# A change to a kernel

A Trainium2 kernel in Tile. Each change is traced through the code before it is run; then its result is given, and at the end why.

## The inputs

From the reference program:

~~~python
D_MODEL = 1024
BATCH = 1
SEQ = 512
DEPTH = 1
N_HEADS_ATTN = 8
HEAD_DIM = 64
V_DIM = 2 * HEAD_DIM
QK_WIDTH = N_HEADS_ATTN * 2 * HEAD_DIM
ATTN_WIDTH = N_HEADS_ATTN * V_DIM
Q_BLOCK = 128
N_BUCKETS = 32
MAX_DISTANCE = 128
CONV_WIDTH = D_MODEL
CONV_K = 3
IN_SPLITS = (QK_WIDTH, 2 * QK_WIDTH, 2 * QK_WIDTH + ATTN_WIDTH,
             2 * QK_WIDTH + ATTN_WIDTH + CONV_WIDTH,
             2 * QK_WIDTH + ATTN_WIDTH + 2 * CONV_WIDTH,
             2 * QK_WIDTH + ATTN_WIDTH + 3 * CONV_WIDTH,
             2 * QK_WIDTH + ATTN_WIDTH + 3 * CONV_WIDTH + D_MODEL)
IN_COLS = 2 * QK_WIDTH + ATTN_WIDTH + 3 * CONV_WIDTH + 2 * D_MODEL
N_GROUPS = 4
EXPERTS_PER_GROUP = 8
N_EXPERTS = N_GROUPS * EXPERTS_PER_GROUP
TOP_K_IN_GROUP = 2
D_EXPERT = 512
EXPERT_BLOCK = 128
LN_EPS = 1e-5
DN_ALPHA = (2 * DEPTH) ** 0.25
DN_BETA = (8 * DEPTH) ** -0.25
kernel_name = "hybrid_diffattn_shortconv_hmoe_deepnorm"
_drawn_inputs = setup_inputs
def setup_inputs(seed: int = 0) -> dict:
    key = jax.random.key(seed)
    ks = jax.random.split(key, 24)
    def nrm(k, shape, scale):
        return jax.random.normal(k, shape, jnp.float32) * scale
    L, D = DEPTH, D_MODEL
    return {
        "x": nrm(ks[0], (BATCH, SEQ, D), 1.0),
        "ln0_g": 1.0 + nrm(ks[1], (D,), 0.02),
        "ln0_b": nrm(ks[2], (D,), 0.02),
        "rel_table": nrm(ks[3], (N_BUCKETS, N_HEADS_ATTN), 0.5),
        "w_in": nrm(ks[4], (L, D, IN_COLS), D ** -0.5),
        "gate_b": nrm(ks[5], (L, 2, D), 0.1),
        "lam_vecs": nrm(ks[6], (L, 4, HEAD_DIM), 0.1),
        "subln_g": 1.0 + nrm(ks[7], (L, V_DIM), 0.02),
        "w_attn_proj": nrm(ks[8], (L, ATTN_WIDTH, D), ATTN_WIDTH ** -0.5),
        "conv_w": nrm(ks[9], (L, CONV_K, CONV_WIDTH), CONV_K ** -0.5),
        "w_conv_proj": nrm(ks[10], (L, CONV_WIDTH, D), CONV_WIDTH ** -0.5),
        "w_out": nrm(ks[11], (L, D, D), D ** -0.5 * DN_BETA),
        "ln1_g": 1.0 + nrm(ks[12], (L, D), 0.02),
        "ln1_b": nrm(ks[13], (L, D), 0.02),
        "w_rg": nrm(ks[14], (L, D, N_GROUPS), D ** -0.5),
        "b_rg": nrm(ks[15], (L, N_GROUPS), 0.01),
        "w_re": nrm(ks[16], (L, D, N_EXPERTS), D ** -0.5),
        "b_re": nrm(ks[17], (L, N_EXPERTS), 0.01),
        "w1": nrm(ks[18], (L, N_EXPERTS, D, D_EXPERT), D ** -0.5),
        "w3": nrm(ks[19], (L, N_EXPERTS, D, D_EXPERT), D ** -0.5),
        "w2": nrm(ks[20], (L, N_EXPERTS, D_EXPERT, D), D_EXPERT ** -0.5 * DN_BETA),
        "ln2_g": 1.0 + nrm(ks[21], (L, D), 0.02),
        "ln2_b": nrm(ks[22], (L, D), 0.02),
    }
def setup_inputs(seed=0):
    import zlib
    import numpy as np
    out = dict(_drawn_inputs(seed))
    spreads = {}
    factors = {'gate_b': 3.258,
     'subln_g': 8.0,
     'b_rg': 192.974,
     'b_re': 21.298,
     'ln2_g': 20.432,
     'ln2_b': 21.196}
    for name, (base, spread) in spreads.items():
        noise = np.random.default_rng([zlib.crc32(name.encode()), seed]).standard_normal(out[name].shape)
        drawn = base * np.exp(spread * noise) if base else spread * noise
        out[name] = __import__('jax').numpy.asarray(drawn.astype(out[name].dtype))
    for name, factor in factors.items():
        out[name] = (out[name] * factor).astype(out[name].dtype)
    return out
~~~

## The kernel

This version passes the check below. Parts that the changes do not touch are left out, as marked.

~~~python
import math
from contextlib import nullcontext
import concourse.bass as bass
from concourse import mybir
F32 = mybir.dt.float32
F32R = mybir.dt.float32r
F16 = mybir.dt.float16
I32 = mybir.dt.int32
AF = mybir.ActivationFunctionType
ALU = mybir.AluOpType
AX = mybir.AxisListType
PSUM = bass.MemoryType.PSUM
DRAM = bass.MemoryType.DRAM
ENG = mybir.EngineType
P = 128
S = 512
D = 1024
NT = S // P
ND = D // P
# ... lines 20 to 27 left out
NE = 32
DE = 512
UP = 4096.0
def trunk(tc, a, out, dbg=None):
    nc = tc.nc
    V, A, T, G, SY = nc.vector, nc.scalar, nc.tensor, nc.gpsimd, nc.sync
# ... lines 34 to 50 left out
    def rsqrt(pool, v, n, tag, by=1.0):
# ... lines 52 to 54 left out
        first = A.activation(y[:], y[:], AF.Exp, scale=-0.5)
# ... lines 56 to 58 left out
        return y, first
# ... lines 60 to 96 left out
    def parts_of(parts):
        return (slice(0, 4), slice(4, 8)) if parts is chunks[0] else (slice(0, 8),)
# ... lines 99 to 115 left out
    for p2 in range(3):
        stream += [f"Q{2 * p2}", f"C{2 * p2}", f"V{p2 + 1}", f"Q{2 * p2 + 1}", f"C{2 * p2 + 1}", f"B{p2}"]
# ... lines 118 to 143 left out
    ps = open_pool("ps", bufs=2, space=PSUM)
# ... lines 145 to 160 left out
        V.tensor_scalar(ve, ve, EPS, None, op0=ALU.add)
# ... lines 162 to 210 left out
    with tc.manual_schedule(engines={ENG.DVE, ENG.Activation, ENG.PE}):
# ... lines 212 to 280 left out
        V.tensor_reduce(ls, lp, axis=AX.X, op=ALU.add)
# ... lines 282 to 321 left out
    def values(p2):
        if p2 == 0:
# ... lines 324 to 361 left out
        V.tensor_tensor(kl[lo], pk[lo], k0[lo].bitcast(F32), op=ALU.subtract)
        V.tensor_tensor(kl[hi], pk[hi], k1[hi].bitcast(F32), op=ALU.subtract)
        return (q0, k0, 0), (q1, k1, 64), kl
    def attention(h, v, qk, when=(4, 9)):
# ... lines 366 to 428 left out
        first, apart = when
        for i in range(NT):
            at = first + apart * i
# ... lines 432 to 434 left out
        later(first + 3 * apart + 24, normed)
# ... lines 436 to 460 left out
    vs, ys = {}, {}
    with tc.manual_schedule(engines={ENG.PE}):
        for what in stream:
# ... lines 464 to 468 left out
            elif what[0] == "C":
                ys[n] = conv(n, conv_in(chunk()))
            else:
                gate(n, ys)
# ... lines 473 to 506 left out
    ps = open_pool("psB", bufs=2, space=PSUM, reuse_waits="tile")
# ... lines 508 to 547 left out
    order = [8 * (2 * b + i) + k for k in range(8) for b in range(2) for i in range(2)]
    wsrc = []
    for e in order:
        if e == order[-2]:
            wsrc.append(None)
        v1, v3 = (a[n][0, e].rearrange("(p j) f -> p j f", p=P) for n in ("w1", "w3"))
        v2 = a["w2"][0, e].rearrange("(j p) d -> p j d", p=P)
# ... lines 555 to 558 left out
        for hf in range(2):
# ... lines 560 to 570 left out
    def load_one(k):
        if wsrc[k] is None:
# ... lines 573 to 592 left out
    ps = open_pool("psE", bufs=1, space=PSUM, reuse_waits="tile")
# ... lines 594 to 612 left out
    cmx, mxf = con2.tile([P, 3], I32, name="cmx"), con2.tile([P, 2], F32, name="mxf")
    ghl = con2.tile([P, NT, NE, 2], F32R, name="ghl")
    def router(t, f):
# ... lines 616 to 619 left out
        if f == 1:
            tiles[t]["turn"] = A.copy(hrT[:], pt[:])
# ... lines 622 to 629 left out
    def statistics(t, between=None):
# ... lines 631 to 635 left out
        if between is not None:
# ... lines 637 to 650 left out
        for hf in range(2):
            js = slice(4 * hf, 4 * hf + 4)
            A.copy(upper(t)[:, js, :], hp[:, js, :])
        for hf in range(1 if t == 3 else 2):
# ... lines 655 to 667 left out
        V.tensor_tensor(lt, plg, lt, op=ALU.add)
# ... lines 669 to 718 left out
        V.tensor_tensor(u, u, w, op=ALU.mult)
# ... lines 720 to 746 left out
    def hot16(xT, n):
        return xT[:, 4:6, :].rearrange("p j q -> p (j q)").bitcast(F16)[:, 0:NT * n * 64].rearrange(
            "p (t n q) -> p t n q", t=NT, n=n)
    def gather_part(gt, hf, n, px, t, parts=(0, 1)):
# ... lines 751 to 753 left out
    def gather_turn(xg, m, xT):
        for hf in range(2):
# ... lines 756 to 759 left out
            for jj in range(4):
                j = 4 * hf + jj
                g, b = gbT[:, 0, j:j + 1], gbT[:, 1, j:j + 1]
                if j in (0, 1, 2, 3, 7):
                    last = A.activation(xT[:, j, :m], px[:, jj, :m], AF.Identity, bias=b, scale=g)
                else:
                    turned = V.tensor_scalar(xT[:, j, :m], px[:, jj, :m], g, b, op0=ALU.mult, op1=ALU.add)
        return last, turned
    def project(c, t0, wh, wl, between=(), parts=None):
        parts = parts or ((0, range(ND)),)
        pds = [ps.tile([P, 512], F32, tag="p1", name="pd", bufs=2)[:, 0:256] for _ in {i for i, _ in parts}]
        between = dict(between)
# ... lines 772 to 788 left out
    with tc.manual_schedule(engines={ENG.PE}):
# ... lines 790 to 801 left out
    tiles = [{} for _ in range(NT)]
    px0 = [ps.tile([P, 512], F32, tag="x", name="px", bufs=2) for _ in range(2)]
    prk = ps.tile([P, 512], F32, tag="p2", name="prk")[:, 0:3 * NE].rearrange("p (t e) -> p t e", t=3)
# ... lines 805 to 820 left out
    def listed(t, out=None):
        out = before(t) if out is None else out
# ... lines 823 to 834 left out
    with tc.manual_schedule(engines={ENG.PE, ENG.Activation}):
# ... lines 836 to 848 left out
    with tc.manual_schedule(engines={ENG.PE, ENG.Activation, ENG.DVE, ENG.Pool}):
# ... lines 850 to 862 left out
        pcn = ps.tile([P, 512], F32, tag="p1", name="pcn", bufs=2)[:, 0:NE]
# ... lines 864 to 883 left out
        for hf in range(2):
# ... lines 885 to 905 left out
        first = big.tile([P, 2048], F32, tag="half", name="first")
# ... lines 907 to 958 left out
    ysbr = pE.tile([P, 2, 512], F32R, name="ysbr", bufs=1)
    xgr = pE.tile([P, D], F32, name="xgr", bufs=1)
    selr, xTr = pE.tile([P, S], F32R, name="selr", bufs=1), pE.tile([P, ND, 64], F32, name="xTr", bufs=1)
    sels = [pE.tile([P, S], F32R, name=f"sel{i}", bufs=1) for i in range(2)]
    yss = [[ysb[:, i, h] for h in range(2)] for i in range(2)]
    lhs = selr[0:NE, 0:P]
    ring += ring0
    acc = hres
    slot = cpk[:, 320:321]
    identr = con2.tile([NE, NE], F32R, name="identr")
    V.tensor_copy(identr[:], cpk[:NE, :NE])
    def up(few, xT, s0, w1, w3, tag="p1", p1=None, js=range(ND)):
        if p1 is None:
            p1 = ps.tile([P, DE], F32, tag=tag, name="p1", bufs=2)
        n = 4 if few else 2
        m, wd = P // n, 2 * DE // n
        for j in js:
            for g in range(n):
                c0 = g * wd % DE
                one = T.matmul(p1[m * g:m * g + m, 0:wd], xT[:, j, s0:s0 + m], (w1, w3)[2 * g // n][j][:, c0:c0 + wd],
                               start=j == 0, stop=j == ND - 1)
                if j == js[0] and g == 0:
                    turns["up"] = one
        return p1
    turns = {"n": 0}
    def act(p1, n):
        hh = first[0:64, 1024:1536]
        A.activation(hh[:, :n], p1[0:64, :n], AF.Silu)
        V.tensor_tensor(hh[:, :n], p1[64:128, :n], hh[:, :n], op=ALU.mult)
        return hh
    def turn(hh, n):
        ph = ps.tile([P, 4, 64], F32, tag="h", name="ph")
        turns["n"] += 1
        c0 = 1536 + 256 * (turns["n"] % 2)
        hT = first[:, c0:c0 + 256].rearrange("p (j q) -> p j q", j=4)
        for jj in range(n):
            one = T.transpose(ph[:, jj, :], hh[:, jj * P:(jj + 1) * P], ident[:64, :64])
        turns["ins"] = one, A.copy(hT[:, :n, :], ph[:, :n, :])
        return hT
    def down_products(few, hT, w2, p2, js=range(4), onto=False):
        for j in js:
            for g in range(4 if few else 2):
                if few:
                    o, l = p2[32 * g:32 * g + 32, 0:256], hT[:, j % 2, 32 * (j // 2):32 * (j // 2) + 32]
                    r = w2[j][:, 256 * g:256 * g + 256]
                else:
                    o, l, r = p2[64 * g:64 * g + 64], hT[:, j, :], w2[j][:, 512 * g:512 * g + 512]
                T.matmul(o, l, r, start=j == 0 and not onto, stop=j == 3)
    def down(hT, w2, y0, y1, gc):
        p2 = ps.tile([P, 512], F32, tag="p2", name="p2")
        down_products(False, hT, w2, p2)
        def parts():
            for y, h, l in ((y0, slice(0, 64), slice(64, 128)), (y1, slice(64, 128), slice(0, 64))):
                A.activation(y[h], p2[h], AF.Copy, scale=gc)
                V.scalar_tensor_tensor(y[l], p2[h], gc, y[h].bitcast(F32), op0=ALU.mult, op1=ALU.subtract)
        return parts
    def spread_sel(lhs, slt, sel):
        pb = ps.tile([P, S], F32, tag="c", name="pb", bufs=2)
        T.matmul(pb[:], lhs, rT[:], start=True, stop=True)
        V.tensor_scalar(sel[:], pb[:], slt, None, op0=ALU.is_equal)
    def spread(parts, piece=slice(0, 8)):
        for hf, t in [(i // NT, i % NT) for i in range(8)][piece]:
            pc = ps.tile([P, 512], F32, tag="cx"[t % 2], name="pc", bufs=2)
            for i, (sel, ys) in enumerate(parts):
                T.matmul(pc[:], sel[:, t * P:(t + 1) * P], ys[hf], start=i == 0, stop=i == len(parts) - 1)
            at = acc[:, t, hf * 512:(hf + 1) * 512]
            added = V.tensor_tensor(at, pc[:], at, op=ALU.add)
        return added
    def row_of(e):
        return bc2(identr[:, e:e + 1], [NE, P])
    def bc2(ap, shape):
        return ap.to_broadcast(shape)
    iota2 = con2.tile([P, 64], F32, name="iota2")
    slot2 = con2.tile([P, 1], F32, name="slot2")
    V.tensor_scalar(iota2[:], iota, 64.0, None, op0=ALU.add)
    V.tensor_scalar(slot2[:], slot, 64.0, None, op0=ALU.add)
    def gate_cols(gt, n, gcols, gc):
        pg = ps.tile([P, 4, 64], F32, tag="h", name="pg")
        for t in range(NT):
            T.matmul(pg[:64 * n, 0, 0:2 * n], gt[:, t, :n, :], gcols[:, t, :, :], start=t == 0, stop=t == NT - 1)
        for i in range(n):
            rows_ = slice(64 * i, 64 * i + 64)
            V.tensor_reduce(gc[rows_], pg[rows_, 0, 2 * i:2 * i + 2], axis=AX.X, op=ALU.add)
    def one_hot(place, n):
        return place[:, 0:NT * n * 64].rearrange("p (t n q) -> p t n q", t=NT, n=n)
    xTs = [xT0, first[:, 0:1024].rearrange("p (j q) -> p j q", j=ND)]
    gc0 = pE.tile([P, 1], F32, name="gc0", bufs=1)
    def word(i, engines=(ENG.PE, ENG.DVE, ENG.Activation)):
        return nc.values_load(cnt[0:1, i:i + 1], engines=list(engines), min_val=0, max_val=4 ** 8 - 1)
    with tc.manual_schedule(engines={ENG.PE}), tc.issue_after(loads0.ins):
        words3 = [word(0)]
        for _ in range(2):
            seen = ps.tile([P, DE], F32, tag="p1", name="seen", bufs=2)
            T.matmul(seen[0:1, 0:1], xTs[0][:, 3, 0:1], xTs[0][:, 7, 0:1], start=True, stop=True)
    G.memset(xgr[:], 0.0)
    G.memset(ysbr[:].bitcast(F32), 0.0)
    every = [ENG.PE, ENG.DVE, ENG.Activation, ENG.Pool, ENG.SP]
    ov = out.rearrange("o (t p) d -> p (o t) d", p=P)
    spare_at = [place(6 * NE + 2 + i) for i in range(4)]
    g2 = spare_at[1].rearrange("p (n d) -> p n d", n=2)
    sm, nmu, ve, y, u = (pE.tile([P, NT, 2], F32, name=n, bufs=1) for n in ("sm", "nmu", "ve", "y2", "u2"))
    def hint(label, after=()):
# ... lines 1061 to 1068 stand in the diff
            for g in range(4):
                y, h0, l0 = ((ys[0], 0, 64), (ys[1], 64, 0))[g // 2]
                cs = slice(256 * (g % 2), 256 * (g % 2) + 256)
                h0, l0 = h0 + 32 * b, l0 + 32 * b
                ps_.append((p2[32 * g:32 * g + 32, 0:256], y[h0:h0 + 32, cs], y[l0:l0 + 32, cs]))
            lows = []
            for src, h, l in ps_:
                high = A.activation(h, src, AF.Copy, scale=gc).ins
                for low_ in lows:
                    tc.declare_no_dep(high, low_, reason="other rows or columns")
                lows.append(V.scalar_tensor_tensor(l, src, gc, h.bitcast(F32), op0=ALU.mult, op1=ALU.subtract).ins)
        return parts
    def act32(p1, b):
        hh = first[0:64, 1024 + 256 * b:1280 + 256 * b]
        one = A.activation(hh, p1[0:64, 0:256], AF.Silu)
        turns["act"] = V.tensor_tensor(hh, p1[64:128, 0:256], hh, op=ALU.mult), one
        return hh
    def turned_rows(hf, rows, m):
        px = ps.tile([P, 4, P], F32, tag="x", name="px", bufs=2)
        r0 = rows.base_partition()
        x = rows.rearrange("s (p j) -> s j p", j=ND)
        for jj in range(4):
            T.transpose(px[:, jj, :m], x[:, 4 * hf + jj, :], ident[r0:r0 + m, r0:r0 + m])
        return px
    def gained_rows(hf, px, xT, m):
        for jj in range(4):
            j = 4 * hf + jj
            g, b = gbT[:, 0, j:j + 1], gbT[:, 1, j:j + 1]
            if jj < 2:
# ... lines 1098 to 1108 stand in the diff
            r = slice(64 * n + 32 * (b % 2), 64 * n + 32 * (b % 2) + 32)
            return gts[r, 2 * q + b // 2:2 * q + b // 2 + 1] if q or b > 1 else gc0[r]
        def piece(*at):
            if done:
# ... lines 1113 to 1128 stand in the diff
            hT = turn(hh, 2)
            piece(4, 8)
        else:
            if turn_next:
                px0_ = turned_rows(0, xgs[:, (q + 1) % 2, :], P)
            hT = turn(hh, 2)
# ... lines 1135 to 1165 stand in the diff
    mb, f, pos = places_[:, 0], places_[:, 1], places_[:, 2:4]
    ones = cpk[:, 256:257]
    def last_places():
        G.tensor_tensor(mb, rk[:, :, pair_of[0]], rk[:, :, pair_of[1]], op=ALU.add)
        G.tensor_scalar(mb, mb, 0.0, None, op0=ALU.is_gt)
        pB = ps.tile([P, DE], F32, tag="p1", name="pB", bufs=2)[:, 0:4]
        T.matmul(pB, cpk[:, P:2 * P], mb, start=True, stop=False)
        for t in range(1, NT):
            T.matmul(pB[:, t:], ones.to_broadcast([P, P]), mb[:, t - 1:t].to_broadcast([P, NT - t]),
                     start=False, stop=t == NT - 1)
        turned_ = V.tensor_copy(f, pB)
        with tc.issue_after(turned_.ins):
            last2 = cntf[:, pair_of[0]:pair_of[1] + 1:pair_of[1] - pair_of[0]]
# ... lines 1179 to 1185 stand in the diff
        G.tensor_scalar(pos[:, 0], f, n0, 1.0, op0=ALU.add, op1=ALU.add)
        G.tensor_scalar(pos[:, 1], f, n0, -1.0, op0=ALU.add, op1=ALU.mult)
        G.tensor_scalar(pos[:, 1], pos[:, 1], float(S), None, op0=ALU.add)
        for i in range(2):
            G.tensor_tensor(pos[:, i], pos[:, i], mb, op=ALU.mult)
            G.tensor_tensor(pos[:, i], pos[:, i], rk[:, :, pair_of[i]], op=ALU.add)
    hots = first[64:128, 1024:1536].rearrange("p (k q) -> p k q", q=64)
    low, lowt = places_[64:128, 0], places_[64:128, 1]
    def slot_hots(i):
        G.tensor_copy(low, pos[0:64, i])
        for t in range(NT):
            for h, at in enumerate((low, pos[64:128, i])):
                G.tensor_scalar(hots[:, 2 * t + h], iota[64:128], at[:, t:t + 1], None, op0=ALU.is_equal)
    def slot_tokens(i):
        pid = ps.tile([P, DE], F32, tag="p1", name="pid", bufs=2)[0:64, 0:1]
        for t in range(NT):
            for h, tok in enumerate((lowt, cpk[64:128, 376:380])):
                T.matmul(pid, hots[:, 2 * t + h], tok[:, t:t + 1], start=t + h == 0, stop=t + h == NT)
        token = places_[0:64, 0, 0:1]
        A.copy(token, pid)
        for b in range(2):
            for g in range(4):
                G.tensor_scalar(idx_[32 * g:32 * g + 32, i, b:b + 1], token[32 * b:32 * b + 32], 4.0, float(g),
                                op0=ALU.mult, op1=ALU.add)
    in_order = tc.manual_schedule(engines={ENG.PE, ENG.DVE, ENG.Activation})
    in_order.__enter__()
    for m in range(NE - 2):
        if m % 2 == 0:
            fetch(xgr[:], m + 1)
        expert_flow(m)
        load_weights(6 * m + 6 + NRING)
        if m == 1:
            G.memset(xgs[:, 0, :], 0.0)
            fetch_rows(1)
        if m % 2 == 1:
            fetch_rows(m // 2 + 2)
        if m < 3:
            with tc.issue_after(loads0.ins):
                words3.append(word(m + 1))
        if m == 4:
            last_places()
            G.tensor_scalar(lowt, cpk[64:128, 376:380], -64.0, None, op0=ALU.add)
        for i in range(2):
            if m == 8 + 2 * i:
                slot_tokens(i)
        for i in range(2):
# ... lines 1232 to 1239 stand in the diff
    onehots = spare_at[0][:, 0:512].rearrange("p (i t q) -> p i t q", i=2, t=NT)
    gates_ = small_[0:64, 528:532].rearrange("p (i b) -> p i b", i=2)
    avg, own = small_[:, 0:128], small_[:, 512:516]
    gains = spare_at[0][:, 512:1024].rearrange("p (i d) -> p i d", i=2)
    for i in range(2):
        for t in range(NT):
            G.tensor_scalar(onehots[:, i, t, :], iota, pos[:, i, t:t + 1], None, op0=ALU.is_equal)
        for b in range(2):
            for g in range(2):
                r = slice(64 * i + 32 * b, 64 * i + 32 * b + 32)
                G.tensor_copy(gates_[32 * g:32 * g + 32, i, b:b + 1], gts[r, NE - 2:NE - 1])
    G.tensor_scalar(avg.rearrange("p (n q) -> p n q", n=4), bc(iota[:, 0:32].unsqueeze(1), [4, 32]),
                    cpk[:, 321:322], 0.25, op0=ALU.is_equal, op1=ALU.mult)
    G.tensor_scalar(own, iota[:, 0:4], cpk[:, 381:382], 1.0, op0=ALU.subtract, op1=ALU.is_equal)
    G.tensor_scalar(own, own, 4.0, None, op0=ALU.mult)
    def spread_rows(k):
        tag = ("p1", "p2", "h", "p1")[k]
        pg = ps.tile([P, 512], F32, tag=tag, name="pg", bufs=2 if tag == "p1" else 1)
        for i in range(2):
            T.matmul(pg[:], bc2(identr[0:4, k:k + 1], [4, P]), rows2[i], start=i == 0, stop=i == 1)
        A.copy(g2[:, k // 2, k % 2 * 512:k % 2 * 512 + 512], pg[:])
    def gains_of():
        for g in range(4):
            A.copy(gains[32 * g:32 * g + 32], g2[32 * g:32 * g + 32, :, 256 * g:256 * g + 256])
    eps2 = pE.tile([P, 1], F32, name="eps2", bufs=1)
    G.memset(eps2[:], EPS / ALPHA ** 2)
    def squares(t, ssq):
        V.tensor_scalar(nmu[:, t, 0:1], sm[:, t, 0:1], sm[:, t, 1:2], -1.0 / D, op0=ALU.add, op1=ALU.mult)
        A.activation(ssq, acc[:, t, :], AF.Square, bias=nmu[:, t, 0:1], accum_out=ve[:, t, 0:1])
    def rstds(ts):
        vt, yt, ut = (x[:, ts, 0] for x in (ve, y, u))
        A.activation(yt, vt, AF.Ln, scale=1.0 / D, bias=eps2[:])
        A.activation(yt, yt, AF.Exp, scale=-0.5)
        G.tensor_scalar(vt, vt, 1.0 / D, EPS / ALPHA ** 2, op0=ALU.mult, op1=ALU.add)
        G.tensor_tensor(ut, vt, yt, op=ALU.mult)
        G.tensor_tensor(ut, ut, yt, op=ALU.mult)
        G.tensor_scalar(ut, ut, -0.5, 1.5, op0=ALU.mult, op1=ALU.add)
        G.tensor_tensor(yt, ut, yt, op=ALU.mult)
    def summed_half(t, hf, parts):
        pc = ps.tile([P, 512], F32, tag="cx"[hf], name="pc", bufs=2)
        for i, (sel, ys) in enumerate(parts):
            product = T.matmul(pc[:], sel[:, t * P:(t + 1) * P], ys[hf], start=i == 0, stop=i == len(parts) - 1)
        ah = acc[:, t, hf * 512:(hf + 1) * 512]
        added = V.tensor_tensor_reduce(ah, pc[:], ah, 1.0, 0.0, op0=ALU.add, op1=ALU.add, accum_out=sm[:, t, hf:hf + 1])
        return product, added
    class Slots:
        def __init__(self, i, b):
            self.i, self.b, self.s0 = i, b, 64 * i + 32 * b
            self.sel = onehots[:, i, :, 32 * b:32 * b + 32]
            self.gc = gates_[:, i, b:b + 1]
            self.xs = small_[:, 1024 + 512 * i + 256 * b:1280 + 512 * i + 256 * b]
            o = small_[:, 256 + 128 * i + 64 * b:320 + 128 * i + 64 * b]
            self.idx = idx_[:, i, b:b + 1]
            self.st, self.mv, self.sb, self.vs, self.ys, self.us, self.mb = (
                o[:, 8 * k:8 * k + l] for k, l in enumerate((6, 6, 6, 1, 1, 1, 2)))
            self.w1, self.w3, self.w2 = weights(NE - 2 + i)
            self.xT = xTs[(NE // 2 - 1) % 2]
            self.hh = first[0:64, 1024 + 256 * b:1280 + 256 * b]
        def up(self, js=range(ND)):
            if js[0] == 0:
                self.p1 = ps.tile([P, DE], F32, tag="p1", name="p1", bufs=2)
            up(True, self.xT, self.s0, self.w1, self.w3, p1=self.p1, js=js)
        def silu(self):
            A.activation(self.hh, self.p1[0:64, 0:256], AF.Silu)
        def gated(self):
            V.scalar_tensor_tensor(self.hh, self.p1[64:128, 0:256], self.gc, self.hh, op0=ALU.mult, op1=ALU.mult)
        def gather(self):
            tag = "c" if self.b else ("p2", "x")[self.i]
            self.p2 = ps.tile([P, 512], F32, tag=tag, name="p2", bufs=1 if tag == "p2" else 2)
            for t in range(NT):
                for g in range(4):
                    T.matmul(self.p2[32 * g:32 * g + 32, 0:256], self.sel[:, t], acc[:, t, 256 * g:256 * g + 256],
                             start=t == 0, stop=False)
        def turn(self):
            self.hT = turn(self.hh, 2)
        def down(self):
            down_products(True, self.hT, self.w2, self.p2, onto=True)
        def all(self):
            self.up()
            self.silu()
            self.gated()
            self.gather()
            self.turn()
            self.down()
            exp_tables()
            self.mean()
            self.rstd()
            self.norm()
            A.preload_act_table_set("silu_and_others")
            self.write()
        def mean(self):
            V.bn_stats(self.st, self.p2[:, 0:256])
            V.bn_aggr(self.mv[:, 4:6], self.st)
            V.tensor_scalar(self.mv[:, 0:4], own, self.mv[:, 4:5], None, op0=ALU.mult)
            self.pm = ps.tile([P, 4, 64], F32, tag="h", name="pm")[:, 0, 0:6]
            T.matmul(self.pm, avg, self.mv, start=True, stop=True)
        def rstd(self):
            V.bn_stats(self.sb, self.pm[:, 0:4])
            V.bn_aggr(self.mb, self.sb)
            V.tensor_scalar(self.vs, self.pm[:, 5:6], self.mb[:, 1:2], EPS / ALPHA ** 2, op0=ALU.add, op1=ALU.add)
            V.scalar_tensor_tensor(self.xs, self.p2[:, 0:256], self.mb[:, 0:1], gains[:, 0, :],
                                   op0=ALU.subtract, op1=ALU.mult)
            A.activation(self.ys, self.vs, AF.Ln)
            A.activation(self.ys, self.ys, AF.Exp, scale=-0.5)
        def norm(self):
            ys, vs, us = self.ys, self.vs, self.us
            V.tensor_tensor(us, vs, ys, op=ALU.mult)
            V.scalar_tensor_tensor(us, us, -0.5, ys, op0=ALU.mult, op1=ALU.mult)
            V.scalar_tensor_tensor(ys, us, 1.5, ys, op0=ALU.add, op1=ALU.mult)
            V.scalar_tensor_tensor(self.xs, self.xs, ys, gains[:, 1, :], op0=ALU.mult, op1=ALU.add)
        def write(self):
            return G.indirect_dma_start(out=out.rearrange("o s (g w) -> (o s g) w", g=4),
                                        out_offset=bass.IndirectOffsetOnAxis(ap=self.idx, axis=0), in_=self.xs,
                                        in_offset=None)
    by_hand = dict(engines={ENG.PE, ENG.DVE, ENG.Activation, ENG.Pool})
    both = [(sels[i], yss[i]) for i in range(2)]
    def last_two():
        a_, b_ = Slots(0, 0), Slots(1, 0)
        with tc.manual_schedule(**by_hand):
            a_.up()
            a_.silu()
            a_.gated()
            for t in range(NT):
                shifted_(t)
# ... lines 1364 to 1371 stand in the diff
            a_.mean()
            a_.rstd()
            A.preload_act_table_set("silu_and_others")
            a_.norm()
            scaled_(0)
            scaled_(1)
            b_.up(range(4, ND))
            b_.silu()
            b_.gated()
# ... lines 1381 to 1388 stand in the diff
            b_.mean()
# ... lines 1390 to 1395 stand in the diff
    def shifted_(t):
        V.scalar_tensor_tensor(ob[t], acc[:, t, :], nmu[:, t, 0:1], g2[:, 0, :], op0=ALU.add, op1=ALU.mult)
    def scaled_(t):
        V.scalar_tensor_tensor(ob[t], ob[t], y[:, t, 0:1], g2[:, 1, :], op0=ALU.mult, op1=ALU.add)
        SY.dma_start(ov[:, t, :], ob[t])
    copied = A.copy(rows2[0], rows_)
    V.tensor_tensor(rows2[1], rows_, rows2[0].bitcast(F32), op=ALU.subtract)
    for t in range(NT):
        for hf in range(2):
            added = summed_half(t, hf, both)
            if t == 0 and hf == 0:
                hint("crowded", (*added, copied))
        if t in (0, 2):
            spread_rows(t)
            spread_rows(t + 1)
        squares(t, sq)
    exp_tables()
    rstds(slice(0, NT))
    A.preload_act_table_set("silu_and_others")
    gains_of()
    in_order.__exit__(None, None, None)
    with tc.If(longest > 128, label="crowded") as crowded:
        fetch(xgr[:], NE - 1)
        with tc.manual_schedule(engines={ENG.PE, ENG.DVE, ENG.Activation}):
            expert_flow(NE - 2, False)
            expert_flow(NE - 1, False)
        A.copy(rows2[0], rows_)
        V.tensor_tensor(rows2[1], rows_, rows2[0].bitcast(F32), op=ALU.subtract)
        spread(both[:1])
        hrow = [place(12 + t // 2)[:, 1024 * (t % 2):1024 * (t % 2) + 1024] for t in range(NT)]
        for t in range(NT):
            SY.dma_start(hrow[t], h1d[t * P:(t + 1) * P, :])
        e1 = pE.tile([P, 1], F32, name="e1", bufs=1)
        V.memset(e1[:], 1.0)
        with tc.For_i(0, NE, 1) as i:
            pick = pE.tile([P, NE], F32, name="pick", bufs=1)
            tmp = first[:, 1024:1024 + NT * NE].rearrange("p (t e) -> p t e", t=NT)
            re, ge_ = pE.tile([P, NT, 1], F32, name="re", bufs=1), pE.tile([P, NT, 1, 2], F32R, name="ge_", bufs=1)
            gef = pE.tile([P, NT, 2], F32, name="gef", bufs=1)
            ce, ci = pE.tile([P, 1], F32, name="ce", bufs=1), pE.tile([P, 1], I32, name="ci", bufs=1)
            V.tensor_scalar(pick[:], iota[:, 0:NE], e1[:], None, op0=ALU.is_equal)
            V.tensor_scalar(lhs, slot[0:NE].to_broadcast([NE, P]), e1[0:NE], None, op0=ALU.is_equal)
            for src, dst in ((rk[:], re[:, :, 0]), (ghl[:, :, :, 0].bitcast(F32), gef[:, :, 0]),
                             (ghl[:, :, :, 1].bitcast(F32), gef[:, :, 1])):
                V.tensor_tensor(tmp, src, bc(pick[:].unsqueeze(1), [NT, NE]), op=ALU.mult)
                V.tensor_reduce(dst, tmp, axis=AX.X, op=ALU.add)
            V.tensor_copy(ge_[:, :, 0, :], gef[:])
            V.tensor_tensor(tmp[:, 0, :], cntf[:], pick[:], op=ALU.mult)
            V.tensor_reduce(ce[:], tmp[:, 0, :], axis=AX.X, op=ALU.add)
            V.tensor_copy(ci[:], ce[:])
            V.tensor_scalar(e1[:], e1[:], 1.0, None, op0=ALU.add)
            n_i = nc.values_load(ci[0:1, 0:1], engines=every, min_val=0, max_val=S)
            with tc.If(n_i > 128):
                for m, (n, jj, w) in enumerate((("w1", 8, 4), ("w3", 8, 4), ("w2", 4, 2))):
                    pat = "o (j p) f -> p (o j) f" if n == "w2" else "o (p j) f -> p (o j) f"
                    v = a[n][0, bass.ds(i, 1)].rearrange(pat, p=P)
                    for hf in range(2):
                        at = (0, 1, 4)[m] + (hf if m == 2 else 2 * hf)
                        SY.dma_start(place(6 + at).rearrange("p (j f) -> p j f", j=w), v[:, w * hf:w * hf + w, :])
                iob, slb = pE.tile([P, 64], F32, name="iob", bufs=1), pE.tile([P, 1], F32, name="slb", bufs=1)
                V.tensor_scalar(iob[:], iota2[:], 64.0, None, op0=ALU.add)
                V.tensor_scalar(slb[:], slot2[:], 64.0, None, op0=ALU.add)
                with tc.For_i(0, S // 64 - 2, 1):
                    gcw = pE.tile([64, 1], F32, tag="gcw", name="gcw")
                    hot = one_hot(sels[0], 1)
                    V.tensor_tensor(hot[:, :, 0, :], bc(re[:], [NT, 64]), bc(iob[:].unsqueeze(1), [NT, 64]),
                                    op=ALU.is_equal)
                    for hf in range(2):
                        px = ps.tile([P, 512], F32, tag="x", name="px", bufs=2)
                        for t in range(NT):
                            T.matmul(px[0:64], hot[:, t, 0, :].bitcast(F32), hrow[t][:, 512 * hf:512 * hf + 512],
                                     start=t == 0, stop=t == NT - 1)
                        V.tensor_copy(xgs[0:64, 0, 512 * hf:512 * hf + 512], px[0:64])
                    gate_cols(hot, 1, ge_[:], gcw)
                    for hf in range(2):
                        gained_rows(hf, turned_rows(hf, xgs[0:64, 0, :], 64), xTs[0], 64)
                    w1, w3, w2 = weights(1)
                    hT = turn(act(up(False, xTs[0], 0, w1, w3), DE), 4)
                    spread_sel(lhs, slb[:], sels[0])
                    down(hT, w2, *yss[0], gcw[:])()
                    spread([(sels[0], yss[0])])
# ... lines 1477 to 1493 left out
    with crowded.Else():
# ... lines 1495 to 1497 left out
_INS = ["x", "ln0_g", "ln0_b", "rel_table", "w_in", "gate_b", "lam_vecs", "subln_g", "w_attn_proj", "conv_w",
        "w_conv_proj", "w_out", "ln1_g", "ln1_b", "w_rg", "b_rg", "w_re", "b_re", "w1", "w3", "w2", "ln2_g", "ln2_b"]
# ... lines 1500 to 1543 left out
~~~

## The check

Each version is built for the chip and then run in the instruction-level simulator with its race detector on. The run must end, and the outputs must be finite and agree with the reference within bounds. A version can fail by a data race, a semaphore race, a deadlock, NaN or inf, wrong values, a read of memory that it has not written, or a refusal by the build. The simulator fills memory that was never written with NaN and refuses most reads of bytes that still belong to an earlier tile. Tile gives a tile its slot at its first write; tiles of one tag take their slots in the order in which the code first writes them, while other ready work may be reordered; a deadlock over slots is found when the kernel is built.

## Change 1, to the kernel above

~~~diff
--- before.py
+++ after.py
@@ -1061,8 +1061,9 @@
         for i, eng in enumerate((ENG.PE, ENG.DVE, ENG.Activation)):
             with tc.issue_after(after[i].ins) if after else nullcontext():
                 tc.mark_branch_hint_location(label, "LikelyTaken", engines=[eng])
-    def down_block(hT, w2, ys, gc, b, tag="p2"):
-        p2 = ps.tile([P, 512], F32, tag=tag, name="p2", bufs=1 if tag == "p2" else 2)
+    def down_block(hT, w2, ys, gc, b, tag="p2", p2=None):
+        if p2 is None:
+            p2 = ps.tile([P, 512], F32, tag=tag, name="p2", bufs=1 if tag == "p2" else 2)
         down_products(True, hT, w2, p2)
         def parts():
             ps_ = []
@@ -1098,11 +1099,13 @@
                 A.activation(xT[:, j, :m], px[:, jj, :m], AF.Identity, bias=b, scale=g)
             else:
                 V.tensor_scalar(xT[:, j, :m], px[:, jj, :m], g, b, op0=ALU.mult, op1=ALU.add)
+    def n_e_of(m):
+        return (words3[order[m] // 8] >> 2 * (order[m] % 8)) & 3
     def expert_flow(m, spread_too=True):
         e, n, q = order[m], m % 2, m // 2
         xT, xTn, s0 = xTs[q % 2], xTs[(q + 1) % 2], 64 * n
         done = [(sels[i], yss[i]) for i in range(2)] if q and spread_too else None
-        n_e = (words3[e // 8] >> 2 * (e % 8)) & 3
+        n_e = n_e_of(m)
         w1, w3, w2 = weights(m)
         sel, ys, lhs = sels[n], yss[n], row_of(e)
         def gate_of(b):
@@ -1113,16 +1116,11 @@
                 spread(done, slice(*at))
         p1 = up(True, xT, s0, w1, w3)
         hh = act32(p1, 0)
-        hint(f"rest{m}", (turns["up"], *turns["act"]))
+        hint(f"more{m}", (turns["up"], *turns["act"]))
         if m == 0:
             gt0_ = one_hot(sels[1], 2)
             V.tensor_tensor(gt0_, bc(rk[:, :, 0:9:8].unsqueeze(3), [NT, 2, 64]),
                             bc(iota.unsqueeze(1).unsqueeze(1), [NT, 2, 64]), op=ALU.is_equal)
-        p1b = ps.tile([P, DE], F32, tag="p1", name="p1", bufs=2)
-        hhb = first[0:64, 1280:1536]
-        with tc.If(n_e > 0):
-            up(True, xT, s0 + 32, w1, w3, p1=p1b)
-            act32(p1b, 1)
         turn_next = n == 1 and q + 1 < NE // 2
         if n == 0:
             piece(0, 4)
@@ -1135,31 +1133,40 @@
             if turn_next:
                 px1_ = turned_rows(1, xgs[:, (q + 1) % 2, :], P)
                 gained_rows(0, px0_, xTn, P)
+                gained_rows(1, px1_, xTn, P)
         spread_sel(lhs, slot, sel)
-        y = down_block(hT, w2, ys, gate_of(0), 0)
         if m == 0:
             gate_cols(gt0_, 2, ghl[:, :, 0:9:8, :], gc0)
-        with tc.If(n_e > 0):
-            hT = turn(hhb, 2)
-            down_block(hT, w2, ys, gate_of(1), 1, "c")()
-        if n == 1 and turn_next:
-            gained_rows(1, px1_, xTn, P)
-        y()
+        p1b = ps.tile([P, DE], F32, tag="p1", name="p1", bufs=2)
+        p2 = ps.tile([P, 512], F32, tag="p2", name="p2", bufs=1)
+        with tc.If(n_e > 0, label=f"more{m}") as more:
+            up(True, xT, s0 + 32, w1, w3, p1=p1b)
+            hh = act32(p1b, 1)
+            hint(f"rest{m}", (turns["up"], *turns["act"]))
+            y = down_block(hT, w2, ys, gate_of(0), 0, p2=p2)
+            hTb = turn(hh, 2)
+            y()
+            down_block(hTb, w2, ys, gate_of(1), 1, "c")()
+            with tc.If(n_e > 1, label=f"rest{m}"):
+                rest(m, n, s0, w1, w3, w2, lhs, gate_of)
+        with more.Else():
+            down_block(hT, w2, ys, gate_of(0), 0, p2=p2)()
         if m < 2:
             gained(m, V)
-        with tc.If(n_e > 1, label=f"rest{m}"):
-            for hf in range(2):
-                gained_rows(hf, turned_rows(hf, xgr[s0:s0 + 64, :], 64), xTr, 64)
-            p1 = up(True, xTr, 0, w1, w3, "x")
-            hh = act32(p1, 0)
-            spread_sel(lhs, slot2[:], selr)
-            hT = turn(hh, 2)
-            down_block(hT, w2, [ysbr[:, h] for h in range(2)], gate_of(2), 0)()
-            with tc.If(n_e > 2):
-                p1 = up(True, xTr, 32, w1, w3, "x")
-                hT = turn(act32(p1, 1), 2)
-                down_block(hT, w2, [ysbr[:, h] for h in range(2)], gate_of(3), 1, "c")()
-            spread([(selr, [ysbr[:, h] for h in range(2)])])
+    def rest(m, n, s0, w1, w3, w2, lhs, gate_of):
+        for hf in range(2):
+            gained_rows(hf, turned_rows(hf, xgr[s0:s0 + 64, :], 64), xTr, 64)
+        p1 = up(True, xTr, 0, w1, w3, "x")
+        hh = act32(p1, 0)
+        spread_sel(lhs, slot2[:], selr)
+        hT = turn(hh, 2)
+        ys = [ysbr[:, h] for h in range(2)]
+        down_block(hT, w2, ys, gate_of(2), 0)()
+        with tc.If(n_e_of(m) > 2):
+            p1 = up(True, xTr, 32, w1, w3, "x")
+            hT = turn(act32(p1, 1), 2)
+            down_block(hT, w2, ys, gate_of(3), 1, "c")()
+        spread([(selr, ys)])
     pair_of = order[-2:]
     places_ = pE.tile([P, 4, NT], F32, name="places", bufs=1)
     idx_ = pE.tile([P, 2, 2], I32, name="idx", bufs=1)
@@ -1179,7 +1186,7 @@
             V.tensor_reduce(mxf[:, 0:1], cntf[:], axis=AX.X, op=ALU.max)
             V.tensor_reduce(mxf[:, 1:2], last2, axis=AX.X, op=ALU.max)
             V.scalar_tensor_tensor(cmx[:, 0:1], mxf[:, 1:2], 2.0, mxf[:, 0:1], op0=ALU.mult, op1=ALU.max)
-            V.tensor_copy(cmx[:, 1:3], last2)
+            V.tensor_copy(cmx[:, 1:2], mxf[:, 1:2])
         G.tensor_tensor(f, cpk[:, 376:380], f, op=ALU.subtract)
         G.tensor_scalar(mb, mb, -1.0, 1.0, op0=ALU.mult, op1=ALU.add)
         n0 = cntf[:, pair_of[0]:pair_of[0] + 1]
@@ -1232,8 +1239,8 @@
             if m == 6 + 2 * i:
                 slot_hots(i)
         if m == 12:
-            longest, n_30, n_31 = (nc.values_load(cmx[0:1, i:i + 1], engines=every, min_val=0, max_val=2 * S)
-                                   for i in range(3))
+            longest, longer = (nc.values_load(cmx[0:1, i:i + 1], engines=every, min_val=0, max_val=2 * S)
+                               for i in range(2))
     small_ = spare_at[2]
     rows_ = place(6 * NE - 12)[0:4, 0:512]
     rows2 = [ysbr[0:4, i] for i in range(2)]
@@ -1364,8 +1371,6 @@
             a_.gather()
             a_.turn()
             a_.down()
-            with tc.If(n_30 > 32):
-                Slots(0, 1).all()
             b_.up(range(0, 4))
             b_.gather()
             exp_tables()
@@ -1381,8 +1386,6 @@
             scaled_(2)
             scaled_(3)
             one = a_.write().ins
-            with tc.If(n_31 > 32):
-                Slots(1, 1).all()
             b_.turn()
             exp_tables()
             b_.down()
@@ -1390,6 +1393,9 @@
             b_.rstd()
             b_.norm()
             other = b_.write().ins
+            with tc.If(longer > 32):
+                for i in range(2):
+                    Slots(i, 1).all()
         tc.declare_no_dep(other, one, reason="the two lists' rows differ")
     ob = [place(6 * NE + 1)[:, 1024:2048], spare_at[3][:, 1024:2048]] + [xgs[:, t, :] for t in range(2)]
     sq = place(6 * NE + 1)[:, 0:1024]
~~~

### Trace

1. The hunks in order.
 - `down_block` gains an argument `p2=None`; given one, it makes no PSUM tile of its own.
 - `n_e_of(m)` takes over the count expression.
 - In `expert_flow` the hint becomes `more{m}`, and the second-block `up`/`act32` moves later.
 - `gained_rows(1, px1_, xTn, P)` moves ahead of `spread_sel`.
 - `p1b` (tag "p1", 2 bufs) and `p2` (tag "p2", 1 buf) are made before `tc.If(n_e > 0)`. The If and a new `more.Else()` both use `p2`, and the old rest block is nested in the If as `rest(...)`.
 - `cmx[:, 1:2]` now holds the larger of the last two counts, and `longest, longer` replace three loads.
 - `last_two` loses two Ifs and gains one at the end running `Slots(0,1).all()` and `Slots(1,1).all()`.

2. `n_e_of`: for m=0, order[0]=0, so word 0 is shifted by 0. For m=1, order[1]=8 gives word 1, shift 0. For m=29, the list for k=7 is 7, 15, 23, 31, so order[29]=15 gives word 1, shift 14. For m=30 and 31 it gives words 2 and 3, shift 14. `words3` starts with `word(0)` and gains `word(m + 1)` after `expert_flow(m)` for m<3, so word 1 exists before m=1. These are the same values as the old expression.

3. Order of the turned activations. For odd m, `px0_` and `px1_` have tag "x" with two buffers. `gained_rows(0, ...)` and now `gained_rows(1, ...)` finish both before the If. The target `xTn` is the other entry of `xTs`; this pair's `up` calls read `xT`, or `xTr` in `rest`. Moving the write earlier therefore meets no reader of the current pair, and both "x" slots are free sooner for `rest`.

4. Hidden rows and turned rows in `first`. `act32(p1b, 1)` returns columns 1280:1536, the same bytes as the old `hhb`. `turn` alternates between 1536 and 1792. With `turns["n"]` at 0, the main turn gives 1 (column 1792), `hTb` gives 2 (1536), and `rest` gives 3 (1792 again). The last overwrites `hT`, but by then `down_block(hT, ...)` has been issued and tracked. The Else reads `hT` at run time only if the If did not run, so its contents at 1792 are intact. In text order the Else reads a region that `rest` overwrote, but only one branch executes. No wrong data is found here.

5. `p1b`: is a slot held badly? Its only accessors are `up(..., p1=p1b)` and `act32(p1b, 1)`, both inside the If. `rest` calls `up` with tag "x", so it asks for no more "p1" slots. The main `p1` was consumed by `act32(p1, 0)`. Nothing in this tag waits on something later.

6. `p2`: who accesses the outer tile, in code order? Its first write is inside the If, in `down_block(hT, w2, ys, gate_of(0), 0, p2=p2)`, and `y()` reads it there. The Else then has `down_block(hT, w2, ys, gate_of(0), 0, p2=p2)()`, which writes and reads the same tile. The last accessor is therefore in the Else, after the whole If body.

7. Is another tile of tag "p2" first written between those points? `rest` is traced inside the If, within `tc.If(n_e > 1, ...)`. It calls `down_block(hT, w2, ys, gate_of(2), 0)()` with default tag and `p2=None`, so it executes `ps.tile([P, 512], F32, tag="p2", ..., bufs=1 ...)`. The tag has one slot, taken by the outer `p2`. A tile's release depends on all its accessors, and one of these is in the Else. The inner tile's first matmul waits for that release. The If body is scheduled as a unit ahead of its Else, so the Else cannot move ahead.

8. By hand for m=0: main `up`, `act32`, `turn`, `spread_sel`, `gate_cols`, enter If. The outer `p2` takes the single slot; `y()` reads it; `hTb` goes to tag "c". Then comes nested `rest`: "x" tiles, `p1` in "x", `pb` in "c", `ph` in "h", then the inner "p2". Free slots are 0 of 1. The Else instructions still have to come before the outer release, and they follow the inner write. This is a cycle at the first expert. It repeats at m=15 and m=29, as it does not depend on data. Before the change, `y()` was the last accessor of the main `p2` and stood before the rest If, so no later branch held it.

9. Could branch exclusivity dissolve the cycle? At run time the two branches never both run. The printed code passes one tile object to both and declares nothing that splits its lifetime, and the release is one per tile. The other tags do not show this shape: the "c" block and "h" tiles are made and finished inside one branch. This question stays open only as far as the scheduler might release per branch.

10. `cmx`: `longest` reads column 0 and `longer` column 1. Column 1 is written from `mxf[:, 1:2]`, itself the reduction over `last2`, before the load at m==12. Converting an F32 count to I32 has the same form as before. Column 2 is neither written nor read. Bounds are 0 to 2*S, which holds.

11. The final `Slots(i, 1)` pair: with counts of, say, 40 and 20, list 1's second block now runs too. Its slots beyond the count are filled by `pos`, where tokens in neither list get places from `f` and `n0`. Those rows carry no match in `rk`, so their gate is zero, and the result is the normed `acc` row. order[-2:] is 23 and 31, with disjoint filler from opposite ends. `gather` reads `acc`, which `last_two` does not modify. No wrong row follows.

12. Slots in that late block: tag "c" for `p2` with two buffers, "h" for `turn` and `pm`, "p1" for `up`. Earlier holders `a_` and `b_` have issued their last reads. `b_.rstd` leaves the exp tables and `silu` follows without a preload. The Trainium skill's ScalarE activation page says a back-end pass puts in a needed load, so this costs time.

13. Weighing: the ordering, counts and output rows hold. The only break is the one-slot tag "p2". The outer tile lives to the Else while `rest` asks for the same slot inside the If, and this is met while building at m=0. The forecast is a deadlock over slots found at the build; the remaining doubt is a scheduler that frees a tile per branch.

Verdict before the run: it deadlocks (chance of passing: 27 in 100).

### Result

The version deadlocked.

~~~text
DeadlockException: Deadlock detected!
Tile p2_5815 (needed by I-5748, BassTileConditionalBlock from kernel.py::1150) is waiting for a slot of tag 'p2' (without tag= or offset=, a tile's tag is its name) of pool 'psE' (bufs=1); all of that tag's slots are held by p2_5650.
If the tiles on a line above must be live at the same time, raise bufs= for their tag or give some of them another tag.
  line 1520, in kernel: with _tile.TileContext(nc) as tc:
~~~

## Why change 1 failed

Another version passed the same check. Against the failing version:

~~~diff
--- before.py
+++ after.py
@@ -1061,9 +1061,8 @@
         for i, eng in enumerate((ENG.PE, ENG.DVE, ENG.Activation)):
             with tc.issue_after(after[i].ins) if after else nullcontext():
                 tc.mark_branch_hint_location(label, "LikelyTaken", engines=[eng])
-    def down_block(hT, w2, ys, gc, b, tag="p2", p2=None):
-        if p2 is None:
-            p2 = ps.tile([P, 512], F32, tag=tag, name="p2", bufs=1 if tag == "p2" else 2)
+    def down_block(hT, w2, ys, gc, b, tag="p2"):
+        p2 = ps.tile([P, 512], F32, tag=tag, name="p2", bufs=1 if tag == "p2" else 2)
         down_products(True, hT, w2, p2)
         def parts():
             ps_ = []
@@ -1138,19 +1137,18 @@
         if m == 0:
             gate_cols(gt0_, 2, ghl[:, :, 0:9:8, :], gc0)
         p1b = ps.tile([P, DE], F32, tag="p1", name="p1", bufs=2)
-        p2 = ps.tile([P, 512], F32, tag="p2", name="p2", bufs=1)
         with tc.If(n_e > 0, label=f"more{m}") as more:
             up(True, xT, s0 + 32, w1, w3, p1=p1b)
             hh = act32(p1b, 1)
             hint(f"rest{m}", (turns["up"], *turns["act"]))
-            y = down_block(hT, w2, ys, gate_of(0), 0, p2=p2)
+            y = down_block(hT, w2, ys, gate_of(0), 0)
             hTb = turn(hh, 2)
             y()
             down_block(hTb, w2, ys, gate_of(1), 1, "c")()
             with tc.If(n_e > 1, label=f"rest{m}"):
                 rest(m, n, s0, w1, w3, w2, lhs, gate_of)
         with more.Else():
-            down_block(hT, w2, ys, gate_of(0), 0, p2=p2)()
+            down_block(hT, w2, ys, gate_of(0), 0)()
         if m < 2:
             gained(m, V)
     def rest(m, n, s0, w1, w3, w2, lhs, gate_of):
@@ -1358,7 +1356,7 @@
             return G.indirect_dma_start(out=out.rearrange("o s (g w) -> (o s g) w", g=4),
                                         out_offset=bass.IndirectOffsetOnAxis(ap=self.idx, axis=0), in_=self.xs,
                                         in_offset=None)
-    by_hand = dict(engines={ENG.PE, ENG.DVE, ENG.Activation, ENG.Pool})
+    by_hand = dict(engines={ENG.PE, ENG.DVE, ENG.Activation})
     both = [(sels[i], yss[i]) for i in range(2)]
     def last_two():
         a_, b_ = Slots(0, 0), Slots(1, 0)
~~~

The outer `p2 = ps.tile([P, 512], F32, tag="p2", name="p2", bufs=1)` is shared by both branches. Its first write is `y = down_block(hT, w2, ys, gate_of(0), 0, p2=p2)` in the If. Its last accessors are in the Else: `down_block(hT, w2, ys, gate_of(0), 0, p2=p2)()`. Between them, `with tc.If(n_e > 1, label=f"rest{m}"):` traces `rest`, whose `down_block(hT, w2, ys, gate_of(2), 0)()` asks for another tile of tag "p2". The tag has one slot. A release depends on all accessors of the tile, so the slot is held until the Else, while the nested block must be ordered before the Else. The block therefore waits for a slot that only later instructions can free.

The message states the slot rule: "p2_5815", needed by a `BassTileConditionalBlock`, waits on tag 'p2' (bufs=1), whose only slot is held by p2_5650. Counting lines in the diff puts kernel.py::1150 on the `rest{m}` If. The message names no expert; the first one, m=0, is likely.

The repair drops the outer tile and the `p2=` argument, so each branch's `down_block` makes its own tile. In the If, `y()` reads that tile last, before `rest` starts. That is a cure: no tile of tag "p2" is used in both branches. The same diff also takes `ENG.Pool` out of `by_hand`, which has no part in the slot that the message names. Before the change, the main `y()` likewise came before the rest block.

On a chip. The build stops while the instructions are being ordered, so no program exists and nothing reaches a chip.

The trace in hindsight. The forecast was right. Step 7 decided it, with step 6 supplying the last accessor in the Else, and step 8 the count of zero free slots out of one. The result settles the doubt left open in step 9 and repeated in step 13: the scheduler did not free the shared tile per branch.

One step is too wide. Step 3 says "For odd m, `px0_` and `px1_` have tag "x"", but `turn_next` needs `q + 1 < NE // 2`, and at m=31 that is 16 < 16, so neither tile is made. This does not touch the verdict. Step 8 also says "`hTb` goes to tag "c"", but `hTb` lies in `first` and its transposes use tag "h"; it is the product of `down_block(hTb, w2, ys, gate_of(1), 1, "c")` that takes tag "c". The count for tag "p2" stays the same.

Step 8's placing at the first expert is likely, since the message names no m. Step 11's zero gates rest on left-out lines that fill `gts`. Its output rows and step 12's late block were not run in this version.

To carry over. When a change makes one pool tile before an If and uses it in both the If and its Else, take its last accessor to be in the Else, and check that nothing inside the If, nested blocks included, needs another slot of that tag beyond its `bufs`.
